# Normalised projection with rotary, three gated attention kinds and output projection

A Trainium2 kernel in raw Bass, and a series of changes to it. Each change is traced through the code, then its result is given.

The kernel runs in stages that pass scratch tensors in DRAM: `memory_stage` projects the memory, `project_stage` turns `x` into queries and keys (rotated for kinds A and B), values and gates, `attend_stage` runs attention for one kind A, B or C, and `finish_stage` projects back and adds `x`. `project_stage` works in two halves of four 512-column chunks; for each of 24 weight tiles PE fills the four banks of `ps`, ACT and DVE empty them into double-buffered tiles, and SP stores them. Queries and keys are split into a high and a low part (`o_hi`, `o_lo`) to keep precision. `attend_stage` walks phases of head and sequence half through `rounds`, overlapping the scores of one phase with the value products of the phase before. Each engine has its own instruction stream, and counting semaphores such as `out_ready`, `multiplied`, `max_ready` and `step` are what order them.

## The inputs

The reference program's inputs, by name, type and shape:

~~~text
x: float32 [1, 4096, 1024]
mem: float32 [1, 256, 1024]
pre_norm: float32 [1, 1024]
w_in: float32 [1, 1024, 3072]
sink_a: float32 [1, 6]
mem_norm: float32 [1, 1024]
w_mem_kv: float32 [1, 1024, 512]
w_out: float32 [1, 1024, 1024]
post_norm: float32 [1, 1024]
~~~

## The kernel

This version passes the check below. Parts that the changes do not touch are left out, as marked.

~~~python
from contextlib import ExitStack
import concourse.bass as bass
from concourse import mybir
F32 = mybir.dt.float32
F32R = mybir.dt.float32r
ALU = mybir.AluOpType
ACT = mybir.ActivationFunctionType
P = 128
D = 1024
KD = D // P
SEQ = 4096
NMEM = 256
HD = 64
CHUNK = 512
HALF = SEQ // 2
NCH = HALF // CHUNK
SCALE = HD ** -0.5
NEG = -1e30
EPS = 1e-6
ROPE_TILES = [0, 1, 2, 3, 8, 9, 10, 11, 12, 13]
PLAIN_TILES = [20, 21]
V_TILES = [4, 14, 15, 16]
GATE_TILES = [5, 6, 7, 17, 18, 19, 22, 23]
ORDER = ROPE_TILES + PLAIN_TILES + V_TILES + GATE_TILES
NT = len(ORDER)
NQK = len(ROPE_TILES) + len(PLAIN_TILES)
QA, KA, QB, KB, QC = 0, 384, 512, 896, 1280
SWAP = [8, 9, 10, 11, 12, 13, 14, 15, 0, 1, 2, 3, 4, 5, 6, 7] + list(range(16, 32))
# ... lines 29 to 32 left out
def memory_stage(nc, io, sc):
    with ExitStack() as ctx:
        sb = lambda n, s, d=F32: ctx.enter_context(nc.sbuf_tensor("m_" + n, s, d))
        sem = lambda n: ctx.enter_context(nc.semaphore("m_" + n))
        MT = NMEM // P
# ... lines 38 to 47 left out
        ps_t = ctx.enter_context(nc.psum_tensor("m_ps_t", [P, 4, CHUNK], F32))
        ps = ctx.enter_context(nc.psum_tensor("m_ps", [P, 4, CHUNK], F32))
# ... lines 50 to 55 left out
            def _(sp):
                sp.dma_start(mem[:], io["mem"].rearrange("(t p) d -> p t d", p=P)).then_inc(loaded, 16)
                sp.dma_start(gain[:], io["mem_gain"].broadcast_to([P, D])).then_inc(loaded, 16)
                sp.dma_start(ident[:], io["ident"]).then_inc(loaded, 16)
                sp.dma_start(w[:], io["w_mem"].rearrange("(k p) n -> p k n", p=P)).then_inc(loaded, 16)
                sp.wait_ge(lo_ready, 1)
                sp.wait_ge(hi_ready, 1)
                sp.dma_start(sc["mk_hi"].rearrange("(t p) n -> p t n", p=P), k_hi[:].bitcast(F32)).then_inc(stored, 16)
                sp.dma_start(sc["mk_lo"].rearrange("(t p) n -> p t n", p=P), k_lo[:].bitcast(F32)).then_inc(stored, 16)
                sp.wait_ge(v_ready, 1)
                sp.dma_start(sc["mv"].rearrange("(t p) n -> p t n", p=P), v[:]).then_inc(stored, 16)
                sp.wait_ge(stored, 48)
            @block.scalar
            def _(act):
                act.wait_ge(loaded, 64)
                for t in range(MT):
                    nc.scalar.activation(um[:, t, :], mem[:, t, :], ACT.Square,
                                         accum_out=ss[:, t:t + 1]).then_inc(squared, 1)
                act.wait_ge(meaned, 1)
                nc.scalar.activation(ss[:, 4:6], ss[:, 2:4], ACT.Sqrt).then_inc(rooted, 1)
                act.wait_ge(multiplied, 1)
                nc.scalar.activation(k_hi[:], ps[:, 0:2, 0:NMEM], ACT.Copy).then_inc(hi_ready, 1)
                act.wait_ge(multiplied, 2)
                nc.scalar.activation(v[:], ps[:, 2:4, 0:256], ACT.Copy).then_inc(v_ready, 1)
            @block.vector
            def _(dve):
                dve.wait_ge(squared, MT)
                nc.vector.tensor_scalar(ss[:, 2:4], ss[:, 0:2], 1.0 / D, EPS, ALU.mult, ALU.add).then_inc(meaned, 1)
                dve.wait_ge(rooted, 1)
                nc.vector.reciprocal(ss[:, 0:2], ss[:, 4:6]).then_inc(inverted, 1)
                dve.wait_ge(inverted, 1)
                for t in range(MT):
                    nc.vector.scalar_tensor_tensor(out=um[:, t, :], in0=mem[:, t, :], scalar=ss[:, t:t + 1],
                                                   in1=gain[:], op0=ALU.mult, op1=ALU.mult).then_inc(scaled, 1)
                dve.wait_ge(transposed, 1)
                nc.vector.tensor_copy(umT[:].rearrange("p (b k) n -> p b (k n)", b=4), ps_t[:]).then_inc(copied, 1)
                dve.wait_ge(hi_ready, 1)
                nc.vector.tensor_tensor(k_lo[:], ps[:, 0:2, 0:NMEM], k_hi[:].bitcast(F32),
                                        ALU.subtract).then_inc(lo_ready, 1)
            @block.tensor
            def _(pe):
                pe.wait_ge(scaled, MT)
                for k in range(KD):
                    for t in range(MT):
                        at = (k % 2) * NMEM + t * P
                        last = nc.tensor.transpose(ps_t[:, k // 2, at:at + P], um[:, t, k * P:(k + 1) * P], ident[:])
                last.then_inc(transposed, 1)
                pe.wait_ge(copied, 1)
                for c in range(2):
                    for k in range(KD):
                        last = nc.tensor.matmul(ps[:, c, 0:NMEM], w[:, k, c * P:(c + 1) * P], umT[:, k, :],
                                                start=k == 0, stop=k == KD - 1)
                last.then_inc(multiplied, 1)
                for t in range(MT):
                    for k in range(KD):
                        last = nc.tensor.matmul(ps[:, 2 + t, 0:256], umT[:, k, t * P:(t + 1) * P], w[:, k, 256:512],
                                                start=k == 0, stop=k == KD - 1)
                last.then_inc(multiplied, 1)
def project_stage(nc, io, sc):
    with ExitStack() as ctx:
        sb = lambda n, s, d=F32: ctx.enter_context(nc.sbuf_tensor("p_" + n, s, d))
        sem = lambda n: ctx.enter_context(nc.semaphore("p_" + n))
# ... lines 118 to 136 left out
        ps = ctx.enter_context(nc.psum_tensor("p_ps", [P, 4, CHUNK], F32))
        ps_t = ctx.enter_context(nc.psum_tensor("p_ps_t", [P, 2, 2, CHUNK], F32))
# ... lines 139 to 152 left out
        XT = HALF // P
        tiles = lambda half, i: half * NT + i
        NR, NQ, NV, NG = len(ROPE_TILES), NQK, len(V_TILES), len(GATE_TILES)
        for half in range(2):
            with nc.Block() as block:
                C0, R0, H0, V0 = (half * n * NCH for n in (NT, NR, NQ, NV))
                def pairs(eng, lo, hi, body, peel=False):
                    end = hi - 2 if peel else hi
                    if half == 0 and lo in (0, NQ) and end - lo > 2:
                        for b in range(2):
                            body(lo + b, b, False)
                        lo += 2
                    if end - lo > 2:
                        with eng.Fori(lo // 2, end // 2) as two:
                            i = 2 * two
                            for b in range(2):
                                body(i + b, b, False)
                    elif end > lo:
                        for b in range(2):
                            body(lo + b, b, False)
                    if peel:
                        for b in range(2):
                            body(end + b, b, end + b == hi - 1)
                @block.sync
                def _(sp):
                    if half == 0:
                        sp.dma_start(gain[:], io["pre_gain"].broadcast_to([P, D])).then_inc(consts, 16)
                        sp.dma_start(ident[:], io["ident"]).then_inc(consts, 16)
                    for t, d in ((cos, "cos"), (sin, "sin")):
                        sp.dma_start(t[:], io[d][:, half * HALF:(half + 1) * HALF]).then_inc(table, 16)
                    def load_x(i, b):
                        sp.dma_start(xb[:, b, :], io["x"][bass.ts(half * XT + i, P), :]).then_inc(x_loaded[b], 16)
                    for b in range(2):
                        load_x(b, b)
# ... lines 187 to 200 left out
                    def store_qk(i, b, last):
                        next_w(i, b, last)
                        for c in range(NCH):
                            sp.wait_ge(out_ready, C0 + i * NCH + c + 1)
                            at = (half * NCH + c) * CHUNK
                            for src, dst in ((o_hi, sc["qk_hi"]), (o_lo, sc["qk_lo"])):
                                sp.dma_start(dst[bass.ts(i, P), at:at + CHUNK], src[:, c % 2, :].bitcast(F32)).then_inc(qk_stored[c % 2], 16)
                    def store_v(i, b, last):
                        next_w(i, b, last)
                        for c in range(NCH):
                            sp.wait_ge(out_ready, C0 + i * NCH + c + 1)
                            at = (half * NCH + c) * CHUNK
                            dst = sc["v"][at:at + CHUNK, bass.ts(i - NQ, P)].rearrange("(t p) n -> p t n", p=P)
                            sp.dma_start(dst, o_v[:, c % 2, :].rearrange("p (t n) -> p t n", n=P)).then_inc(v_stored[c % 2], 16)
                    def store_g(i, b, last):
                        next_w(i, b, last)
                        for c in range(NCH):
                            sp.wait_ge(out_ready, C0 + i * NCH + c + 1)
                            at = (half * NCH + c) * CHUNK
                            sp.dma_start(sc["gate"][bass.ts(i - NQ - NV, P), at:at + CHUNK],
# ... lines 221 to 224 left out
                    for b in range(2):
                        sp.wait_ge(qk_stored[b], 32 * (NCH // 2) * NQ * (half + 1))
                        sp.wait_ge(v_stored[b], 16 * (NCH // 2) * NV * (half + 1))
                        sp.wait_ge(g_stored[b], 16 * (NCH // 2) * NG * (half + 1))
# ... lines 229 to 233 left out
                def _(act):
                    XB = half * XT
# ... lines 236 to 244 left out
                    def part(i, b):
                        act.wait_ge(u_turned, XB + i + 1)
                        nc.scalar.activation(uT_hi[:, :, bass.ts(i, P)],
                                             ps_t[:, b, :, :].rearrange("p a (k n) -> p (a k) n", n=P),
                                             ACT.Copy).then_inc(uT_hi_ready, 1)
                    act.wait_ge(consts, 32)
                    square(0, 0)
                    square(1, 1)
# ... lines 253 to 259 left out
                    def w_part(i, b):
                        act.wait_ge(w_loaded[b], 16 * half * (NT // 2) + (i - b) * 8 + 16)
                        if half or not isinstance(i, int) or i >= 2:
                            act.wait_ge(multiplied, C0 + (i - 1) * NCH)
                        nc.scalar.activation(w_hi[:, b, :, :].rearrange("p k n -> p (k n)"), w_raw[:, b, :],
                                             ACT.Copy).then_inc(w_hi_ready, 1)
                    w_part(0, 0)
                    def rope(i, b, last):
                        w_part(i + 1, 1 - b)
                        for c in range(NCH):
                            act.wait_ge(rotated, R0 + i * NCH + c + 1)
                            wait_stored(act, qk_stored, i, c, NQ, 32)
                            nc.scalar.activation(o_hi[:, c % 2, :], rot[:, c % 2, :], ACT.Copy).then_inc(hi_ready, 1)
                    def plain(i, b, last):
                        w_part(i + 1, 1 - b)
                        for c in range(NCH):
                            act.wait_ge(multiplied, C0 + i * NCH + c + 1)
                            wait_stored(act, qk_stored, i, c, NQ, 32)
                            nc.scalar.activation(o_hi[:, c % 2, :], ps[:, c, :], ACT.Copy).then_inc(hi_ready, 1)
                    def values(i, b, last):
                        w_part(i + 1, 1 - b)
                        for c in range(NCH + 1):
                            if c < NCH:
                                act.wait_ge(multiplied, C0 + i * NCH + c + 1)
                                n = V0 + (i - NQ) * NCH + c
                                if not isinstance(n, int) or n >= 2:
                                    act.wait_ge(v_turned, n - 1)
                                nc.scalar.activation(vT[:, c % 2, :], ps[:, c, :], ACT.Copy).then_inc(vT_ready, 1)
                            if c > 0:
                                act.wait_ge(v_turned, V0 + (i - NQ) * NCH + c)
                                wait_stored(act, v_stored, i - NQ, c - 1, NV, 16)
                                nc.scalar.activation(o_v[:, (c - 1) % 2, :], ps_t[:, (c - 1) % 2, 0, :],
                                                     ACT.Copy).then_inc(out_ready, 1)
                    def gates(i, b, last):
                        if not last:
                            w_part(i + 1, 1 - b)
                        for c in range(NCH):
                            act.wait_ge(multiplied, C0 + i * NCH + c + 1)
                            wait_stored(act, g_stored, i - NQ - NV, c, NG, 16)
                            nc.scalar.activation(o_g[:, c % 2, :], ps[:, c, :], ACT.Silu).then_inc(out_ready, 1)
                    pairs(act, 0, NR, rope)
                    pairs(act, NR, NQ, plain)
                    act.wait_ge(out_ready, C0 + NQ * NCH)
                    pairs(act, NQ, NQ + NV, values)
                    pairs(act, NQ + NV, NT, gates, peel=True)
                @block.vector
                def _(dve):
                    XB = half * XT
                    def normalise(i, b):
                        dve.wait_ge(squared, XB + i + 1)
                        nc.vector.tensor_scalar(ss[:, b, 1:2], ss[:, b, 0:1], 1.0 / D, EPS,
                                                ALU.mult, ALU.add).then_inc(meaned, 1)
# ... lines 312 to 316 left out
                    def part(i, b):
                        dve.wait_ge(uT_hi_ready, XB + i + 1)
                        nc.vector.tensor_tensor(uT_lo[:, :, bass.ts(i, P)],
                                                ps_t[:, b, :, :].rearrange("p a (k n) -> p (a k) n", n=P),
                                                uT_hi[:, :, bass.ts(i, P)].bitcast(F32),
                                                ALU.subtract).then_inc(uT_lo_ready, 1)
                    normalise(0, 0)
# ... lines 324 to 336 left out
                    w_part(0, 0)
                    dve.wait_ge(table, 32 * (half + 1))
                    def low(i, c, src, kind_n):
                        dve.wait_ge(hi_ready, kind_n)
                        last = nc.vector.tensor_tensor(o_lo[:, c % 2, :], src, o_hi[:, c % 2, :].bitcast(F32), ALU.subtract)
                        last.then_inc(out_ready, 1)
                    def rope(i, b, last):
                        w_part(i + 1, 1 - b)
                        for c in range(NCH):
                            at = c * CHUNK
                            n = R0 + i * NCH + c
                            dve.wait_ge(multiplied, C0 + i * NCH + c + 1)
                            if not isinstance(n, int) or n >= 1:
                                dve.wait_ge(rotated, n)
                            if not isinstance(n, int) or n >= 2:
                                dve.wait_ge(out_ready, C0 + i * NCH + c - 1)
                            dve.nop(nofuse=True)
                            nc.vector.stream_shuffle(turned[:], ps[:, c, :], SWAP).then_inc(chain, 1)
                            nc.vector.tensor_tensor(rot[:, c % 2, :], ps[:, c, :], cos[:, at:at + CHUNK],
                                                    ALU.mult).then_inc(straight, 1)
                            dve.wait_ge(chain, 2 * n + 1)
                            nc.vector.tensor_tensor(turned[:], turned[:], sin[:, at:at + CHUNK],
                                                    ALU.mult).then_inc(chain, 1)
                            dve.wait_ge(chain, 2 * n + 2)
                            dve.wait_ge(straight, n + 1)
                            nc.vector.tensor_tensor(rot[:, c % 2, :], rot[:, c % 2, :], turned[:],
# ... lines 363 to 365 left out
                    def plain(i, b, last):
                        w_part(i + 1, 1 - b)
                        for c in range(NCH):
                            dve.wait_ge(multiplied, C0 + i * NCH + c + 1)
                            low(i, c, ps[:, c, :], H0 + i * NCH + c + 1)
                    def others(i, b, last):
                        if not last:
                            w_part(i + 1, 1 - b)
                    pairs(dve, 0, NR, rope)
                    pairs(dve, NR, NQ, plain)
                    pairs(dve, NQ, NT, others, peel=True)
                @block.tensor
                def _(pe):
                    XB = half * XT
                    pe.wait_ge(consts, 32)
                    def turn(i, b):
                        pe.wait_ge(u_ready, XB + i + 1)
# ... lines 383 to 395 left out
                    def product(i, b, c):
                        n = C0 + i * NCH + c
                        if not isinstance(n, int) or n >= NCH:
                            pe.wait_ge(out_ready, n - NCH + 1)
                        for k in range(KD):
                            last = split_product(nc, ps[:, c, :], w_hi[:, b, k, :], w_lo[:, b, k, :],
# ... lines 402 to 408 left out
                    def turn_v(i, c):
                        n = V0 + (i - NQ) * NCH + c
                        pe.wait_ge(vT_ready, n + 1)
                        if not isinstance(n, int) or n >= 2:
                            pe.wait_ge(out_ready, C0 + i * NCH + c - 1)
                        for t in range(CHUNK // P):
                            last = nc.tensor.transpose(ps_t[:, c % 2, 0, t * P:(t + 1) * P],
# ... lines 416 to 455 left out
def strided(start, n, step):
    return slice(start, start + (n - 1) * step + 1, step)
def attend_stage(nc, io, sc, kind):
# ... lines 459 to 461 left out
    PLANS = [units_of(kind, s) for s in range(2)]
    FLAT = [[u for g in plan for u in g] for plan in PLANS]
    NU = len(FLAT[0])
    NP = NU // 2
    NG = len(PLANS[0])
    EARLY = 12 if kind == "B" else 1
    LAG = 4 if kind == "B" else 2
    NKEY = NMEM if kind == "C" else SEQ
# ... lines 470 to 479 left out
    MERGED = NG - NCH
    def ge(eng, sem, value):
        if not isinstance(value, int) or value > 0:
            eng.wait_ge(sem, value)
    with ExitStack() as ctx:
        sb = lambda n, shape, d=F32: ctx.enter_context(nc.sbuf_tensor(kind + "_" + n, shape, d))
        sem = lambda n: ctx.enter_context(nc.semaphore(kind + "_" + n))
# ... lines 487 to 492 left out
        pT = sb("pT", [P, 2, 2, 2 * P])
        stat = sb("stat", [P, 2, 2, NU])
        coef = sb("coef", [P, 2, NU])
        mask = sb("mask", [P, 2 * P])
        ident = sb("ident", [P, P])
        y = sb("y", [HD, 2, CHUNK])
        work = sb("work", [P, 8, NU])
        if kind == "A":
            sink = sb("sink", [P, 2, heads])
            sink_now = sb("sink_now", [P, 2, 2])
            sink_ready = sem("sink_ready")
        if kind == "B":
            o16 = sb("o16", [HD, 16, P])
            sel = sb("sel", [P, 2 * P + 8 + 32 + 40])
            sel16, sel4 = sel[:, 0:P], sel[:, P:2 * P]
            back16, back4 = sel[:, 256:264], sel[:, 264:296]
            col16, col4 = sel[:, 296:312], sel[:, 312:316]
            bcol16, bcol4 = sel[:, 316:332], sel[:, 332:336]
            moved = sb("moved", [P, 2, 5, P])
            moved_back = moved[:, :, :, :].rearrange("p a b n -> p (a b) n")
        ps_s = ctx.enter_context(nc.psum_tensor(kind + "_ps_s", [P, 2, 2, 2 * P], F32))
        ps_t = ctx.enter_context(nc.psum_tensor(kind + "_ps_t", [P, 2, 2, 2 * P], F32))
        ps_o = ctx.enter_context(nc.psum_tensor(kind + "_ps_o", [P, 2, CHUNK], F32))
        ps_x = ctx.enter_context(nc.psum_tensor(kind + "_ps_x", [P, 2, CHUNK], F32))
        consts = sem("consts")
        q_loaded = [sem(f"q_loaded{s}") for s in range(2)]
        k_loaded = [sem(f"k_loaded{s}") for s in range(2)]
        v_loaded = [sem(f"v_loaded{s}") for s in range(2)]
        gate_loaded = [sem(f"gate_loaded{b}") for b in range(2)]
        y_stored = [sem(f"y_stored{b}") for b in range(2)]
        scores_ready, max_ready, sums_ready = sem("scores_ready"), sem("max_ready"), sem("sums_ready")
        weighted, turned, turned_copied = sem("weighted"), sem("turned"), sem("turned_copied")
        values_done = sem("values_done")
        kept = sem("kept")
        bank_read, y_ready = sem("bank_read"), sem("y_ready")
        coef_ready = sem("coef_ready")
        spread, gathered, shifted, exps_ready = sem("spread"), sem("gathered"), sem("shifted"), sem("exps_ready")
        step, spread_back, gathered_back = sem("step"), sem("spread_back"), sem("gathered_back")
        CONSTS = 32 if kind == "C" else 48
        DVE_STEPS = 5 if kind == "B" else 1
        def rounds(eng, scores, second):
            def round_(a, c):
                for slot in range(NP + LAG):
                    scores(a, slot) if a else None
                    second(c, slot) if c else None
            round_((0, 0), None)
            round_((0, 1), (0, 0))
            with eng.Fori(1, heads) as h:
                round_((h, 0), (h - 1, 1))
                round_((h, 1), (h, 0))
            for slot in range(NP + LAG):
                second((heads - 1, 1), slot)
        def number(phase):
            return phase[0] * 2 + phase[1]
        with nc.Block() as block:
            @block.sync
            def _(sp):
                sp.dma_start(mask[:], io["mask" + kind]).then_inc(consts, 16)
                sp.dma_start(ident[:], io["ident"]).then_inc(consts, 16)
                if kind == "A":
                    sp.dma_start(sink[:, 0, :], io["sink"].broadcast_to([P, heads])).then_inc(consts, 16)
                if kind == "B":
                    sp.dma_start(sel[:], io["sel"]).then_inc(consts, 16)
                def load_q(h, s):
                    rows = bass.ds(q_row + h * HD, HD)
                    cols = slice(s * HALF, (s + 1) * HALF)
                    sp.dma_start(q[0:HD, s, :].bitcast(F32), sc["qk_hi"][rows, cols]).then_inc(q_loaded[s], 16)
                    sp.dma_start(q[HD:P, s, :].bitcast(F32), sc["qk_lo"][rows, cols]).then_inc(q_loaded[s], 16)
                def load_k(h, s):
                    n = NMEM if kind == "C" else HALF
                    hi, lo, row = {"A": (sc["qk_hi"], sc["qk_lo"], KA + (h // 3) * HD),
                                   "B": (sc["qk_hi"], sc["qk_lo"], KB + h * HD),
                                   "C": (sc["mk_hi"], sc["mk_lo"], h * HD)}[kind]
                    for part, place in ((hi, k_hi), (lo, k_lo)):
                        for half in range(2):
                            sp.dma_start(place[half * HD:(half + 1) * HD, s * HALF:s * HALF + n].bitcast(F32),
                                         part[bass.ds(row, HD), s * HALF:s * HALF + n]).then_inc(k_loaded[s], 16)
                def load_v(h, s):
                    sp.nop(nofuse=True)
                    if kind == "C":
                        sp.dma_start(v["v1"][:, 0, 0:2, :], sc["mv"][:, bass.ts(h, HD)].rearrange(
                            "(t p) n -> p t n", p=P)).then_inc(v_loaded[s], 16)
                        return
                    col = (h // 3) * HD if kind == "A" else P + h * HD
                    rows = sc["v"][s * HALF:(s + 1) * HALF, bass.ds(col, HD)]
                    views = {"v16": ("(p r) n -> p r n", dict(r=16)), "v1": ("(b p) n -> p b n", dict(p=P))}
                    for n in kinds_v:
                        if n == "v4":
# ... lines 581 to 586 left out
                def head(h, first):
# ... lines 588 to 609 left out
                    load_v(h, 0)
                    if not first:
                        sp.wait_ge(values_done, p1 * NP + NP)
                    load_v(h, 1)
                head(0, True)
                with sp.Fori(1, heads) as h:
                    head(h, False)
            @block.tensor
            def _(pe):
                pe.wait_ge(consts, CONSTS)
                def scores(phase, slot):
                    h, s = phase
                    n = number(phase) * NP + slot
                    if slot >= NP:
                        if kind == "B":
                            exchange(phase, slot - NP)
                        return
                    if slot == 0:
                        pe.wait_ge(q_loaded[s], 32 * h + 32)
# ... lines 629 to 631 left out
                    for j in range(2):
# ... lines 633 to 635 left out
                        keys = strided(u.k[0], u.keys, u.k[1])
                        nc.tensor.matmul(out, w, k_hi[:, keys], start=True, stop=False)
                        last = nc.tensor.matmul(out, w, k_lo[:, keys], start=False, stop=True)
                    last.then_inc(scores_ready, 1)
                def exchange(phase, k):
                    p, s = number(phase), phase[1]
                    if k == 1:
                        pe.wait_ge(spread, p + 1)
                        for x in range(2):
                            nc.tensor.matmul(ps_x[:, 0, 16 * x:16 * x + 16], moved[:, x, 0, :], col16,
                                             start=True, stop=True)
                            for c in range(NCH):
                                at = 32 + 16 * x + 4 * c
                                last = nc.tensor.matmul(ps_x[:, 0, at:at + 4], moved[:, x, 1 + c, :], col4,
                                                        start=True, stop=True)
                        last.then_inc(gathered, 1)
                    if k == 3:
                        pe.wait_ge(spread_back, p + 1)
                        nc.tensor.matmul(ps_x[:, 1, 0:16], moved_back[:, 0, :], bcol16, start=True, stop=True)
                        for c in range(NCH):
                            last = nc.tensor.matmul(ps_x[:, 1, 16 + 4 * c:20 + 4 * c], moved_back[:, 1 + c, :], bcol4,
                                                    start=True, stop=True)
                        last.then_inc(gathered_back, 1)
                def times_values(phase, e):
# ... lines 660 to 662 left out
                    for j in range(2):
# ... lines 664 to 672 left out
                        for i, (name, half, tile) in enumerate(u.tiles):
                            at = 2 - len(u.tiles) + i
                            last = nc.tensor.matmul(ps_o[0:HD, bank % 2, strided(u.out[0], P, u.out[1])],
                                                    v[name][:, half, tile, :], pT[:, e % 2, j, at * P:(at + 1) * P],
                                                    start=n in first_of and i == 0,
                                                    stop=e in last_of and j == 1 and i == len(u.tiles) - 1,
                                                    skip_group_check=True)
                    last.then_inc(values_done, 1)
                def second(phase, slot):
# ... lines 682 to 697 left out
                                                       probs[:, s, 2 * e + j, at * P:(at + 1) * P], ident[:])
                    last.then_inc(turned, 1)
                    if e > 0:
                        times_values(phase, e - 1)
                    if e == NP - 1:
                        times_values(phase, e)
                rounds(pe, scores, second)
            @block.vector
            def _(dve):
                dve.wait_ge(consts, CONSTS)
                if kind == "A":
                    nc.vector.tensor_scalar(sink[:, 1, :], sink[:, 0, :], -1.0, None, ALU.mult).then_inc(coef_ready, 1)
                    dve.wait_ge(coef_ready, 1)
                C1 = 1 if kind == "A" else 0
                def scores(phase, slot):
                    h, s = phase
                    p = number(phase)
                    if slot >= NP:
                        (exchange if kind == "B" else inverse)(phase, slot - NP)
                        return
                    n = p * NP + slot
                    dve.wait_ge(scores_ready, n + 1)
                    ge(dve, turned, n + 1 - 2 * NP)
                    if kind == "A" and slot == 0:
                        dve.nop(nofuse=True)
                        nc.vector.tensor_copy(sink_now[:, s, :], sink[:, :, bass.ds(h, 1)].rearrange(
                            "p a o -> p (a o)")).then_inc(sink_ready, 1)
                        dve.wait_ge(sink_ready, p + 1)
                    dve.nop(nofuse=True)
                    for j in range(2):
                        u = FLAT[s][2 * slot + j]
                        a = 2 * P - u.keys
                        start = sink_now[:, s, 1:2] if kind == "A" else 3e38
                        last = nc.vector.tensor_tensor_reduce(
                            out=probs[:, s, 2 * slot + j, a:], in0=ps_s[:, slot % 2, j, a:], in1=mask[:, a:],
                            scale=-SCALE, scalar=start, op0=ALU.add, op1=ALU.min,
                            accum_out=stat[:, s, 0, u.column:u.column + 1])
                    last.then_inc(max_ready, 1)
                def inverse(phase, k):
                    p, s = number(phase), phase[1]
                    if k == 1:
                        dve.wait_ge(sums_ready, p * NP + NP)
                        if kind == "A":
                            dve.wait_ge(exps_ready, p + 1)
                            nc.vector.tensor_tensor(work[:, 1, :], work[:, 0, :], stat[:, s, 1, :],
                                                    ALU.add).then_inc(step, 1)
                            dve.wait_ge(step, p + 1)
                            nc.vector.reciprocal(coef[:, s, :], work[:, 1, :]).then_inc(coef_ready, 1)
                        else:
                            nc.vector.reciprocal(coef[:, s, :], stat[:, s, 1, :]).then_inc(coef_ready, 1)
                def exchange(phase, k):
                    p, s = number(phase), phase[1]
                    n = [p * DVE_STEPS + (2 if k == 2 else 0)]
                    def own(ins):
                        n[0] = n[0] + 1
                        ins.then_inc(step, 1)
                        dve.wait_ge(step, n[0])
                    m1 = stat[:, s, 0, 32:48]
                    x = ps_x[:, 0, 0:64].rearrange("p (a x n) -> p a x n", a=2, x=2)
                    if k == 0:
                        dve.wait_ge(sums_ready, p * NP + NP)
                        for a in range(2):
# ... lines 760 to 775 left out
                    if k == 2:
                        dve.wait_ge(exps_ready, p + 1)
                        ex = work[:, 3, :]
                        nc.vector.tensor_tensor(work[:, 4, 0:32].rearrange("p (a n) -> p a n", a=2),
# ... lines 780 to 799 left out
                def second(phase, slot):
# ... lines 801 to 812 left out
                    for d in ([done] if slot < NP + LAG - 1 else [NP - 3, NP - 2, NP - 1]):
                        if d in last_of and last_of[d] >= MERGED:
                            finish_bank(phase, d, last_of[d] - MERGED)
                def finish_bank(phase, d, c):
# ... lines 817 to 829 left out
                        dve.wait_ge(bank_read, n + 1)
                        nc.vector.tensor_tensor(y[:, c % 2, :], y[:, c % 2, :], gate[:, c % 2, :],
                                                ALU.mult).then_inc(y_ready, 1)
                    else:
                        nc.vector.tensor_tensor(y[:, c % 2, :], out, gate[:, c % 2, :], ALU.mult).then_inc(bank_read, 1)
                rounds(dve, scores, second)
            @block.scalar
            def _(act):
                done_sem = y_ready if kind == "B" else bank_read
                act.wait_ge(consts, CONSTS)
                def load_gate(phase, c, first=False):
                    h, s = phase
                    n = number(phase) * NCH + c
                    ge(act, done_sem, n - 1)
                    act.dma_start(gate[:, c % 2, :], sc["gate"][bass.ds(y_row + h * HD, HD),
                                  s * HALF + c * CHUNK:s * HALF + (c + 1) * CHUNK]).then_inc(gate_loaded[c % 2], 16)
                def store(phase, c):
                    h, s = phase
                    act.wait_ge(done_sem, number(phase) * NCH + c + 1)
                    act.dma_start(sc["y"][bass.ds(y_row + h * HD, HD), s * HALF + c * CHUNK:s * HALF + (c + 1) * CHUNK],
                                  y[:, c % 2, :]).then_inc(y_stored[c % 2], 16)
                def scores(phase, slot):
                    h, s = phase
                    p = number(phase)
                    if slot >= NP:
                        if kind == "A" and slot == NP:
                            act.wait_ge(max_ready, p * NP + NP)
                            nc.scalar.activation(work[:, 0, :], stat[:, s, 0, :], ACT.Exp,
                                                 bias=sink_now[:, s, 0:1]).then_inc(exps_ready, 1)
                        if kind == "B" and slot == NP + 1:
                            act.wait_ge(shifted, 2 * p + 1)
                            nc.scalar.activation(work[:, 3, :], work[:, 2, :], ACT.Exp).then_inc(exps_ready, 1)
                        return
                    act.wait_ge(max_ready, p * NP + slot + 1)
                    for j in range(2):
                        u = FLAT[s][2 * slot + j]
                        place = probs[:, s, 2 * slot + j, 2 * P - u.keys:]
                        last = nc.scalar.activation(place, place, ACT.Exp, scale=-1.0,
                                                    bias=stat[:, s, 0, u.column:u.column + 1],
                                                    accum_out=stat[:, s, 1, u.column:u.column + 1])
                    last.then_inc(sums_ready, 1)
                def second(phase, slot):
# ... lines 872 to 889 left out
                    for d in ([e - 2] if e < NP - 1 else [NP - 3, NP - 2, NP - 1]):
                        if d in last_of and last_of[d] < MERGED:
                            keep(phase, d, last_of[d])
                    for d in ([e - 3] if e < NP - 1 else [NP - 4, NP - 3, NP - 2, NP - 1]):
                        if d in last_of and last_of[d] >= MERGED:
                            c = last_of[d] - MERGED
                            if c + 2 < NCH:
# ... lines 897 to 907 left out
def finish_stage(nc, io, sc, out):
    with ExitStack() as ctx:
        sb = lambda n, s, d=F32: ctx.enter_context(nc.sbuf_tensor("f_" + n, s, d))
        sem = lambda n: ctx.enter_context(nc.semaphore("f_" + n))
        TW = 256
        NB = SEQ // TW
# ... lines 914 to 924 left out
        ps = ctx.enter_context(nc.psum_tensor("f_ps", [P, 4, 2, CHUNK], F32))
# ... lines 926 to 933 left out
        with nc.Block() as block:
            @block.sync
            def _(sp):
                def load_y(i, b):
                    for k in range(0, KD, 4):
                        sp.dma_start(yT[:, b, k:k + 4, :], sc["y"][k * P:(k + 4) * P, bass.ts(i, TW)].rearrange(
                            "(k p) n -> p k n", p=P)).then_inc(y_loaded[b], 16)
                def load_x(i, b):
                    sp.dma_start(xb[:, b, :], io["x"][bass.ts(i, P), :]).then_inc(x_loaded[b], 16)
                def store(i, b):
                    sp.wait_ge(added, i + 1)
                    sp.dma_start(out[bass.ts(i, P), :], o[:, b, :]).then_inc(stored[b], 16)
                sp.dma_start(gain[:], io["post_gain"].broadcast_to([P, D])).then_inc(gain_loaded, 16)
                load_y(0, 0)
                for k in range(KD):
                    if k >= 2:
                        sp.wait_ge(w_lo_ready, k - 1)
                    sp.dma_start(w_raw[:, k % 2, :], io["w_out"][k * P:(k + 1) * P, :]).then_inc(w_loaded[k % 2], 16)
                load_y(1, 1)
                load_x(0, 0)
                load_x(1, 1)
                with sp.Fori(0, NB // 2 - 1) as two:
                    i = 2 * two
                    for b in range(2):
                        for t in range(2):
                            store(2 * (i + b) + t, t)
                            load_x(2 * (i + b) + t + 2, t)
                        sp.wait_ge(y_lo_ready, i + b + 1)
                        load_y(i + b + 2, b)
                for t in range(4):
                    store(2 * NB - 4 + t, t % 2)
                    if t < 2:
                        load_x(2 * NB - 2 + t, t)
                for b in range(2):
                    sp.wait_ge(stored[b], 16 * NB)
            @block.scalar
            def _(act):
                def part(i, b):
                    act.wait_ge(y_loaded[b], 32 * ((i - b) // 2) + 32 if isinstance(i, int) else 16 * (i - b) + 32)
                    if not isinstance(i, int) or i >= 2:
                        act.wait_ge(multiplied, 2 * i - 2)
                    nc.scalar.activation(y_hi[:, b, :, :], yT[:, b, :, :], ACT.Copy).then_inc(y_hi_ready, 1)
                def square(i, b):
                    act.wait_ge(multiplied, i + 1)
                    nc.scalar.activation(junk[:], ps[:, b, :, :].rearrange("p a n -> p (a n)"), ACT.Square,
                                         accum_out=ss[:, b % 2, 0:1]).then_inc(squared, 1)
                    act.wait_ge(meaned, i + 1)
                    nc.scalar.activation(ss[:, b % 2, 2:3], ss[:, b % 2, 1:2], ACT.Sqrt).then_inc(rooted, 1)
                part(0, 0)
                for k in range(KD):
                    act.wait_ge(w_loaded[k % 2], 16 * (k // 2) + 16)
                    nc.scalar.activation(w_hi[:, k, :], w_raw[:, k % 2, :], ACT.Copy).then_inc(w_hi_ready, 1)
                part(1, 1)
                with act.Fori(0, NB // 2 - 1) as two:
                    i = 2 * two
                    for b in range(2):
                        for t in range(2):
                            square(2 * (i + b) + t, 2 * b + t)
                        part(i + b + 2, b)
                for t in range(4):
                    square(2 * NB - 4 + t, t)
# ... lines 995 to 1038 left out
            def _(pe):
                def product(i, b):
                    pe.wait_ge(y_lo_ready, i + 1)
                    for t in range(2):
                        if not isinstance(i, int) or i >= 2:
                            pe.wait_ge(normed, 2 * i + t - 3)
                        for c in range(2):
                            for k in range(KD):
                                if isinstance(i, int) and i == 0 and t == 0 and c == 0:
                                    pe.wait_ge(w_lo_ready, k + 1)
                                y, cols = slice(t * P, (t + 1) * P), slice(c * CHUNK, (c + 1) * CHUNK)
                                last = split_product(nc, ps[:, 2 * b + t, c, :], y_hi[:, b, k, y], y_lo[:, b, k, y],
                                                     w_hi[:, k, cols], w_lo[:, k, cols], k == 0, k == KD - 1)
                        last.then_inc(multiplied, 1)
                product(0, 0)
                product(1, 1)
                with pe.Fori(1, NB // 2) as two:
                    i = 2 * two
                    for b in range(2):
                        product(i + b, b)
def build(nc, io, out):
    scratch = lambda n, s, d=F32: nc.dram_tensor("scratch_" + n, s, d, kind="Internal").ap()
# ... lines 1061 to 1095 left out
def kernel(x, mem, pre_norm, w_in, sink_a, mem_norm, w_mem_kv, w_out, post_norm):
# ... lines 1097 to 1107 left out
    io = {n: nc.dram_tensor(f"in_{n}", a.shape, F32, kind="ExternalInput").ap() for n, a in given.items()}
    out = nc.dram_tensor("out_0", [SEQ, D], F32, kind="ExternalOutput").ap()
# ... lines 1110 to 1113 left out
~~~

## The check

Each version is built for the chip and then run in the instruction-level simulator with its race detector on. The run must end, and the outputs must be finite and agree with the reference within bounds. A version can fail by a data race (a PSUM bank conflict among them), a semaphore race, a deadlock, NaN or inf, wrong values, a read of memory that it has not written, or a refusal by the build. The simulator fills memory that was never written with NaN and refuses most reads of bytes that still belong to an earlier tile.

## Change 1, to the kernel above

~~~diff
--- before.py
+++ after.py
@@ -299,7 +299,6 @@
                             nc.scalar.activation(o_g[:, c % 2, :], ps[:, c, :], ACT.Silu).then_inc(out_ready, 1)
                     pairs(act, 0, NR, rope)
                     pairs(act, NR, NQ, plain)
-                    act.wait_ge(out_ready, C0 + NQ * NCH)
                     pairs(act, NQ, NQ + NV, values)
                     pairs(act, NQ + NV, NT, gates, peel=True)
                 @block.vector
@@ -350,7 +349,6 @@
                                 dve.wait_ge(rotated, n)
                             if not isinstance(n, int) or n >= 2:
                                 dve.wait_ge(out_ready, C0 + i * NCH + c - 1)
-                            dve.nop(nofuse=True)
                             nc.vector.stream_shuffle(turned[:], ps[:, c, :], SWAP).then_inc(chain, 1)
                             nc.vector.tensor_tensor(rot[:, c % 2, :], ps[:, c, :], cos[:, at:at + CHUNK],
                                                     ALU.mult).then_inc(straight, 1)
@@ -499,8 +497,6 @@
         work = sb("work", [P, 8, NU])
         if kind == "A":
             sink = sb("sink", [P, 2, heads])
-            sink_now = sb("sink_now", [P, 2, 2])
-            sink_ready = sem("sink_ready")
         if kind == "B":
             o16 = sb("o16", [HD, 16, P])
             sel = sb("sel", [P, 2 * P + 8 + 32 + 40])
@@ -528,7 +524,6 @@
         coef_ready = sem("coef_ready")
         spread, gathered, shifted, exps_ready = sem("spread"), sem("gathered"), sem("shifted"), sem("exps_ready")
         step, spread_back, gathered_back = sem("step"), sem("spread_back"), sem("gathered_back")
-        CONSTS = 32 if kind == "C" else 48
         DVE_STEPS = 5 if kind == "B" else 1
         def rounds(eng, scores, second):
             def round_(a, c):
@@ -568,7 +563,6 @@
                             sp.dma_start(place[half * HD:(half + 1) * HD, s * HALF:s * HALF + n].bitcast(F32),
                                          part[bass.ds(row, HD), s * HALF:s * HALF + n]).then_inc(k_loaded[s], 16)
                 def load_v(h, s):
-                    sp.nop(nofuse=True)
                     if kind == "C":
                         sp.dma_start(v["v1"][:, 0, 0:2, :], sc["mv"][:, bass.ts(h, HD)].rearrange(
                             "(t p) n -> p t n", p=P)).then_inc(v_loaded[s], 16)
@@ -616,7 +610,7 @@
                     head(h, False)
             @block.tensor
             def _(pe):
-                pe.wait_ge(consts, CONSTS)
+                pe.wait_ge(consts, 48 if kind != "C" else 32)
                 def scores(phase, slot):
                     h, s = phase
                     n = number(phase) * NP + slot
@@ -704,7 +698,7 @@
                 rounds(pe, scores, second)
             @block.vector
             def _(dve):
-                dve.wait_ge(consts, CONSTS)
+                dve.wait_ge(consts, 48 if kind != "C" else 32)
                 if kind == "A":
                     nc.vector.tensor_scalar(sink[:, 1, :], sink[:, 0, :], -1.0, None, ALU.mult).then_inc(coef_ready, 1)
                     dve.wait_ge(coef_ready, 1)
@@ -718,16 +712,10 @@
                     n = p * NP + slot
                     dve.wait_ge(scores_ready, n + 1)
                     ge(dve, turned, n + 1 - 2 * NP)
-                    if kind == "A" and slot == 0:
-                        dve.nop(nofuse=True)
-                        nc.vector.tensor_copy(sink_now[:, s, :], sink[:, :, bass.ds(h, 1)].rearrange(
-                            "p a o -> p (a o)")).then_inc(sink_ready, 1)
-                        dve.wait_ge(sink_ready, p + 1)
-                    dve.nop(nofuse=True)
                     for j in range(2):
                         u = FLAT[s][2 * slot + j]
                         a = 2 * P - u.keys
-                        start = sink_now[:, s, 1:2] if kind == "A" else 3e38
+                        start = sink[:, 1, bass.ds(h, 1)] if kind == "A" else 3e38
                         last = nc.vector.tensor_tensor_reduce(
                             out=probs[:, s, 2 * slot + j, a:], in0=ps_s[:, slot % 2, j, a:], in1=mask[:, a:],
                             scale=-SCALE, scalar=start, op0=ALU.add, op1=ALU.min,
@@ -747,7 +735,7 @@
                             nc.vector.reciprocal(coef[:, s, :], stat[:, s, 1, :]).then_inc(coef_ready, 1)
                 def exchange(phase, k):
                     p, s = number(phase), phase[1]
-                    n = [p * DVE_STEPS + (2 if k == 2 else 0)]
+                    n = [p * DVE_STEPS]
                     def own(ins):
                         n[0] = n[0] + 1
                         ins.then_inc(step, 1)
@@ -836,7 +824,7 @@
             @block.scalar
             def _(act):
                 done_sem = y_ready if kind == "B" else bank_read
-                act.wait_ge(consts, CONSTS)
+                act.wait_ge(consts, 48 if kind != "C" else 32)
                 def load_gate(phase, c, first=False):
                     h, s = phase
                     n = number(phase) * NCH + c
@@ -855,7 +843,7 @@
                         if kind == "A" and slot == NP:
                             act.wait_ge(max_ready, p * NP + NP)
                             nc.scalar.activation(work[:, 0, :], stat[:, s, 0, :], ACT.Exp,
-                                                 bias=sink_now[:, s, 0:1]).then_inc(exps_ready, 1)
+                                                 bias=sink[:, 0, bass.ds(h, 1)]).then_inc(exps_ready, 1)
                         if kind == "B" and slot == NP + 1:
                             act.wait_ge(shifted, 2 * p + 1)
                             nc.scalar.activation(work[:, 3, :], work[:, 2, :], ACT.Exp).then_inc(exps_ready, 1)
~~~

This change drops `act`'s `out_ready` wait before `values`, several nops and the `sink_now` staging, so `sink` is indexed by `h` directly, inlines `CONSTS`, and starts the `step` count in `exchange` at `p * DVE_STEPS` for every `k`. Two things are to be checked: whether `out_ready` counts chunks in order across `plain` and `values`, and whether each `step` wait at `k == 2` covers the instruction before it.

In half 0 `C0` is 0, `NCH` is 4 and `NQ` is 12, so the rope and `plain` tiles account for 48 increments of `out_ready`, all made by DVE in `low`. ACT makes its first one on `o_v` in `values` with `i` 12. Its waits before that reach `multiplied` 50 and `v_turned` 1. Count 50 is `product` with `n` 49, which waited for `out_ready` 46; `turn_v` with `n` 0 skips its `out_ready` wait. These waits guarantee 46, so DVE may still be subtracting for tile 11, `c` 2. ACT's increment then becomes the 47th. SP's wait for that chunk, `C0 + i * NCH + c + 1` = 47, passes, and it stores `o_lo[:, 0, :]` unfinished.

The kernel gives two of five `DVE_STEPS` to `k == 1`. Starting from `p * DVE_STEPS`, `own` at `k == 2` asks for 5p+1 when `step` already holds 5p+2, so it does not cover its own instruction. That is a second fault. `attend_stage` loads the `sc["qk_hi"]` that `project_stage` stores, so the race on `out_ready` is met first.

Verdict: it fails with a semaphore race.

Result: the version failed with a semaphore race.

~~~text
SemaphoreRace: Activation (I-709) increments semaphore 134:p_out_ready from 48 to 49 and is not ordered after SP (I-12890)'s wait for it >= 47, which can be met by DVE (I-1315) (incremented it to 47) and also by this update: on hardware the wait may pass after either.
~~~

## Change 2, to the kernel above

~~~diff
--- before.py
+++ after.py
@@ -299,7 +299,6 @@
                             nc.scalar.activation(o_g[:, c % 2, :], ps[:, c, :], ACT.Silu).then_inc(out_ready, 1)
                     pairs(act, 0, NR, rope)
                     pairs(act, NR, NQ, plain)
-                    act.wait_ge(out_ready, C0 + NQ * NCH)
                     pairs(act, NQ, NQ + NV, values)
                     pairs(act, NQ + NV, NT, gates, peel=True)
                 @block.vector
@@ -350,7 +349,7 @@
                                 dve.wait_ge(rotated, n)
                             if not isinstance(n, int) or n >= 2:
                                 dve.wait_ge(out_ready, C0 + i * NCH + c - 1)
-                            dve.nop(nofuse=True)
+                            dve.wait_ge(table, 32 * (half + 1))
                             nc.vector.stream_shuffle(turned[:], ps[:, c, :], SWAP).then_inc(chain, 1)
                             nc.vector.tensor_tensor(rot[:, c % 2, :], ps[:, c, :], cos[:, at:at + CHUNK],
                                                     ALU.mult).then_inc(straight, 1)
@@ -568,7 +567,6 @@
                             sp.dma_start(place[half * HD:(half + 1) * HD, s * HALF:s * HALF + n].bitcast(F32),
                                          part[bass.ds(row, HD), s * HALF:s * HALF + n]).then_inc(k_loaded[s], 16)
                 def load_v(h, s):
-                    sp.nop(nofuse=True)
                     if kind == "C":
                         sp.dma_start(v["v1"][:, 0, 0:2, :], sc["mv"][:, bass.ts(h, HD)].rearrange(
                             "(t p) n -> p t n", p=P)).then_inc(v_loaded[s], 16)
@@ -719,11 +717,11 @@
                     dve.wait_ge(scores_ready, n + 1)
                     ge(dve, turned, n + 1 - 2 * NP)
                     if kind == "A" and slot == 0:
-                        dve.nop(nofuse=True)
+                        dve.wait_ge(consts, CONSTS)
                         nc.vector.tensor_copy(sink_now[:, s, :], sink[:, :, bass.ds(h, 1)].rearrange(
                             "p a o -> p (a o)")).then_inc(sink_ready, 1)
                         dve.wait_ge(sink_ready, p + 1)
-                    dve.nop(nofuse=True)
+                    dve.wait_ge(consts, CONSTS)
                     for j in range(2):
                         u = FLAT[s][2 * slot + j]
                         a = 2 * P - u.keys
@@ -747,7 +745,7 @@
                             nc.vector.reciprocal(coef[:, s, :], stat[:, s, 1, :]).then_inc(coef_ready, 1)
                 def exchange(phase, k):
                     p, s = number(phase), phase[1]
-                    n = [p * DVE_STEPS + (2 if k == 2 else 0)]
+                    n = [p * DVE_STEPS]
                     def own(ins):
                         n[0] = n[0] + 1
                         ins.then_inc(step, 1)
~~~

This change drops `act`'s `out_ready` wait before `values` and the nop in `load_v`, replaces three `dve` nops with repeated waits on `table` or `consts`, and removes the `k == 2` offset in `exchange`. Two things are to be checked: whether each `step` wait at `k == 2` implies its own producer has finished, and whether DVE's `plain` increments of `out_ready` precede those of `values`.

Without its offset, `exchange` counts from `n = [p * DVE_STEPS]` at `k == 2` too. The removed 2 stands for the increments made at `k == 1`, leaving three of five. They raise `step` to 5p+3, 5p+4 and 5p+5, while `own` waits for 5p+1, 5p+2 and 5p+3. Each wait is met two instructions early, so none implies its own producer has finished. The Trainium skill, page "VectorE: DVE Perf Modes", says the DRAIN does not make a same-engine read-after-write safe. This fault sits in kind B attention, which loads what `project_stage` stored, so an earlier fault there is met first.

In half 0 DVE's `plain` increments end at `out_ready` 48. ACT's first increment in `values` follows waits for `multiplied` 50 and `v_turned` 1. `product` with `n` 49 waited for `out_ready` 46, and `turn_v` with `n` 0 for no `out_ready` value. While DVE still works on tile 11, `c` 2, ACT can raise the count from 46 to 47. SP's wait in `store_qk` then accepts ACT's value chunk as DVE's low part: a semaphore race.

Verdict: it fails with a semaphore race.

Result: the version failed with a semaphore race.

~~~text
SemaphoreRace: Activation (I-709) increments semaphore 134:p_out_ready from 48 to 49 and is not ordered after SP (I-13080)'s wait for it >= 47, which can be met by DVE (I-1331) (incremented it to 47) and also by this update: on hardware the wait may pass after either.
~~~

## Change 3, to the kernel above

~~~diff
--- before.py
+++ after.py
@@ -299,7 +299,6 @@
                             nc.scalar.activation(o_g[:, c % 2, :], ps[:, c, :], ACT.Silu).then_inc(out_ready, 1)
                     pairs(act, 0, NR, rope)
                     pairs(act, NR, NQ, plain)
-                    act.wait_ge(out_ready, C0 + NQ * NCH)
                     pairs(act, NQ, NQ + NV, values)
                     pairs(act, NQ + NV, NT, gates, peel=True)
                 @block.vector
@@ -747,7 +746,7 @@
                             nc.vector.reciprocal(coef[:, s, :], stat[:, s, 1, :]).then_inc(coef_ready, 1)
                 def exchange(phase, k):
                     p, s = number(phase), phase[1]
-                    n = [p * DVE_STEPS + (2 if k == 2 else 0)]
+                    n = [p * DVE_STEPS]
                     def own(ins):
                         n[0] = n[0] + 1
                         ins.then_inc(step, 1)
~~~

This change removes `act`'s wait on `out_ready` between the `plain` and `values` tiles, and makes `exchange` start its `step` count at `p * DVE_STEPS` for `k == 2` as for `k == 0`. Two things are to be checked: whether every `out_ready` value names the same finished chunk to all its waiters, and whether `own` at `k == 2` waits for the increment of its own instruction.

`out_ready` has two producers: DVE in `low` for the 12 tiles up to `NQ`, which is 48 increments in half 0, then ACT in `values` and `gates`. Its waiters take a number as a chunk: 47 means tile 11, `c` 2, to SP in `store_qk`, and to PE before `product` with `n` 50 overwrites `ps[:, 2, :]`. Between `plain` and its first `o_v` copy, ACT waits for `multiplied` 48, 49 and 50 and for `v_turned` 1. The product behind 50 has `n` 49 and waited for `n - NCH + 1` = 46; `turn_v` with `n` 0 adds no `out_ready` wait. DVE can therefore stand at 46 when ACT increments. The count reads 47 with the subtraction for that chunk still to come, and SP sends out `o_lo[:, 0, :]` too soon.

`own` at `k == 2` now waits for 5p+1 to 5p+3, while its three instructions bring `step` to 5p+3 to 5p+5, after the two that the removed offset stood for. No wait there covers its own instruction, a second fault. It lies in `attend_stage`, which reads the stored projections, so the race comes first.

Verdict: it fails with a semaphore race.

Result: the version failed with a semaphore race.

~~~text
SemaphoreRace: Activation (I-709) increments semaphore 134:p_out_ready from 48 to 49 and is not ordered after SP (I-13090)'s wait for it >= 47, which can be met by DVE (I-1331) (incremented it to 47) and also by this update: on hardware the wait may pass after either.
~~~

## Change 4, to the kernel above

~~~diff
--- before.py
+++ after.py
@@ -836,7 +836,7 @@
             @block.scalar
             def _(act):
                 done_sem = y_ready if kind == "B" else bank_read
-                act.wait_ge(consts, CONSTS)
+                act.wait_ge(consts, 48 if kind != "C" else 32)
                 def load_gate(phase, c, first=False):
                     h, s = phase
                     n = number(phase) * NCH + c
@@ -855,7 +855,7 @@
                         if kind == "A" and slot == NP:
                             act.wait_ge(max_ready, p * NP + NP)
                             nc.scalar.activation(work[:, 0, :], stat[:, s, 0, :], ACT.Exp,
-                                                 bias=sink_now[:, s, 0:1]).then_inc(exps_ready, 1)
+                                                 bias=sink[:, 0, bass.ds(h, 1)]).then_inc(exps_ready, 1)
                         if kind == "B" and slot == NP + 1:
                             act.wait_ge(shifted, 2 * p + 1)
                             nc.scalar.activation(work[:, 3, :], work[:, 2, :], ACT.Exp).then_inc(exps_ready, 1)
~~~

This change writes the scalar engine's `consts` threshold in place and takes the bias of the kind A `Exp` into `work` from `sink` at column `h` instead of from `sink_now`. Two things are to be checked: whether the `consts` wait orders that read of `sink` after its load, and whether `bass.ds(h, 1)` selects the phase's head as a bias operand, inside the loop and outside it.

For kind A three loads add to `consts`: `mask`, `ident` and `sink[:, 0, :]`, 16 each, 48 in all. The expression in place gives 48 for A, and `act` waits for it before any other work. The Trainium skill, page "DMA: Bandwidth & Descriptors", says only the full count means the data has landed, and 48 is the full total of these loads. DVE's `tensor_scalar` writes `sink[:, 1, :]`, the other row of `[P, 2, heads]`. The read of row 0 is ordered after its load.

`rounds` calls `scores` with `h` 0 as an integer and with `h` from `eng.Fori(1, heads)`; `LAG` is 2, so slot `NP` is reached once per phase. `sink[:, 0, bass.ds(h, 1)]` is one fp32 column, `[P, 1]`, a per-partition bias at a multiple of four bytes. DVE's `tensor_copy` puts that same column in `sink_now[:, s, 0:1]`, since `a` is the outer index of `(a o)`, so the value is unchanged. `Exp` still follows `max_ready` at `p * NP + NP`, and `sink_now` merely loses a reader.

Verdict: it passes the check.

Result: the version passed the check.
